# A change to a kernel

A Trainium2 kernel in raw Bass. Each change is traced through the code before it is run; then its result is given, and at the end why.

## The inputs

From the reference program:

~~~python
D_MODEL = 1024
BATCH = 1
SEQ = 256
DEPTH = 2
N_A = DEPTH // 2
N_B = DEPTH - N_A
CONV_WIDTH = 31
N_HEADS = 8
HEAD_DIM = 64
V_DIM = 2 * HEAD_DIM
QK_WIDTH = 2 * N_HEADS * HEAD_DIM
V_WIDTH = N_HEADS * V_DIM
N_BUCKETS = 32
MAX_DISTANCE = 128
Q_BLOCK = 128
N_EXPERTS = 16
N_GROUPS = 4
EXPERTS_PER_GROUP = N_EXPERTS // N_GROUPS
TOP_K = 2
D_EXPERT = 512
ALPHA = (2.0 * DEPTH) ** 0.25
BETA = (8.0 * DEPTH) ** -0.25
LN_EPS = 1e-5
DEPTH_2 = 1
ATTN_HEADS = 8
ATTN_KV_GROUPS = 2
IDX_HEADS = 4
IDX_DIM = 64
TOPK_MAX = 256
NUM_BUCKETS = 32
HGRN_HEADS = 4
HGRN_DIM = 128
HGRN_CHUNK = 64
CONV_W = 512
CONV_K = 3
D_FF = 4 * D_MODEL
ATTN_W = ATTN_HEADS * HEAD_DIM
KV_W = ATTN_KV_GROUPS * HEAD_DIM
HGRN_W = HGRN_HEADS * HGRN_DIM
N_BRANCH = 3
EPS = 1e-6
SPLITS = (ATTN_W, KV_W, KV_W,
          IDX_HEADS * IDX_DIM, IDX_DIM, IDX_HEADS,
          HGRN_W, HGRN_W, HGRN_W, HGRN_W,
          CONV_W, CONV_W, CONV_W,
          N_BRANCH * D_MODEL)
def setup_inputs(seed=0):
    out = dict(first_inputs(seed))
    for name, value in second_inputs(seed + 1).items():
        if name != "x":
            out[name + "_2"] = value
    return out
def setup_inputs(seed=0):
    import zlib
    import numpy as np
    out = dict(_drawn_inputs(seed))
    spreads = {}
    factors = {'b_subln_g': 2.743,
     'q_norm_g_2': 8.0,
     'k_norm_g_2': 8.0,
     'hgrn_norm_g_2': 8.0,
     'ln_mlp_g_2': 3.355}
    for name, (base, spread) in spreads.items():
        noise = np.random.default_rng([zlib.crc32(name.encode()), seed]).standard_normal(out[name].shape)
        drawn = base * np.exp(spread * noise) if base else spread * noise
        out[name] = __import__('jax').numpy.asarray(drawn.astype(out[name].dtype))
    for name, factor in factors.items():
        out[name] = (out[name] * factor).astype(out[name].dtype)
    return out
~~~

## The kernel

This version passes the check below. Parts that the changes do not touch are left out, as marked.

~~~python
from contextlib import ExitStack
import math
import concourse.bass as bass
from concourse import mybir
F32 = mybir.dt.float32
F32R = mybir.dt.float32r
I32 = mybir.dt.int32
ALU = mybir.AluOpType
ACT = mybir.ActivationFunctionType
AX = mybir.AxisListType.X
P = 128
D = 1024
T = 256
NT = T // P
KD = D // P
HALF = 512
RING = 3
BLK = 4096
# ... lines 19 to 24 stand in the diff
DVE_TAPS = len(DVE_CHUNKS) * CONV
STACK = 4
STRIP = P // STACK
STEPS = 8
PADDED = CONV - 1 + T + 2
REACH = T + STACK * (STEPS - 1)
HEADS = 8
HD = 64
VD = 128
EXPERTS = 16
GROUPS = 4
PER_GROUP = EXPERTS // GROUPS
# ... lines 37 to 40 left out
MOE_FIRST = ((0, 5, 6, 7, 1, 4, 2, 3), (4, 5, 6, 7, 0, 1, 2, 3))
ALPHA = (2.0 * LAYERS) ** 0.25
# ... lines 43 to 66 left out
def program(nc, a, out):
    ctx = ExitStack()
    with ctx:
# ... lines 70 to 72 left out
        def sem(name):
            if name not in sems:
                sems[name] = ctx.enter_context(nc.semaphore(name))
            return sems[name]
        ring = sb("ring", [P, RING, BLK])
        with nc.sbuf_tensor("tok_hi_r", [P, NT, D], F32) as tok_hi:
            pass
        xtok = sb("xtok", [P, NT, D])
        res = sb("res", [P, NT, D])
        rows, mhT_hi, mhT_lo = [], [], []
        for i in range(2):
            with nc.sbuf_tensor(f"rows{i}", [P, 2, D], F32) as gains:
                rows.append(gains)
            if i == 0:
                with nc.sbuf_tensor("tok_lo_r", [P, NT, D], F32) as tok_lo:
# ... lines 88 to 93 left out
        mean_w = sb("mean_w", [P, P])
        earlier = sb("earlier", [P, P])
# ... lines 96 to 101 left out
        eps_ln = sb("eps_ln", [P, 1])
# ... lines 103 to 113 left out
        with nc.sbuf_tensor("below_sel", [P, 3 * BLK], F32), nc.sbuf_tensor("sel_r", [P, 2, NT, 2 * P], F32) as sel_r, \
                nc.sbuf_tensor("selT_r", [P, 2, T], F32) as sel_T:
            pass
        O_AT = 7 * KD * T
        with nc.sbuf_tensor("below_o", [P, O_AT], F32), nc.sbuf_tensor("o_r", [P, 2, 4, T], F32) as o_r:
            pass
        arena = sb("arena", [P, ARENA])
        with nc.sbuf_tensor("wslots", [P, 2, BLK], F32) as wslots, nc.sbuf_tensor("moe_x", [P, 2, D], F32) as moe_x, \
                nc.sbuf_tensor("y_r", [P, 2, D], F32) as y_r:
# ... lines 123 to 125 left out
        with nc.sbuf_tensor("x_rep", [P, 3, STACK, REACH], F32) as x_rep:
# ... lines 127 to 141 left out
                                          **dict(zip(names, shape)))
                return view
            take.at = at
            return take
        def again_(first, *shape):
            return carve(first)(*shape)
        take = carve(0)
        sig = take(4, T)
        b2row = again_(take.at[0], D)
# ... lines 151 to 157 stand in the diff
        onehot = take(BIAS_LINE)
        params = take(2, P)
        wdw = take(CONV * KD)
        wcol = take(STEPS, KD, STACK)
        rep_first = take(2, STACK, REACH)
        assert take.at[0] <= 3 * BLK
        def shifted_rows(c):
            return rep_first[:, c - 2] if c < 4 else x_rep[:, c - 4] if c < 7 else rep_last[:, 0]
        def stacked(c):
            where = (rows[0][:, 0, :], rows[0][:, 1, :], rows[1][:, 0, :], rows[1][:, 1, :], res[:, 0, :], res[:, 1, :])
# ... lines 168 to 191 left out
        vtok = take(NT, D)
# ... lines 193 to 197 left out
        otok = take(NT, D)
        osq = take(D)
# ... lines 200 to 229 left out
        def again(first, *shape):
            return carve(first)(*shape)
# ... lines 232 to 243 left out
        yh = res[:, 0, :].rearrange("p (t n) -> p t n", t=NT)
        hgs = res[:, 1, :].rearrange("p (t n) -> p t n", t=NT)
        blockmask = sb("blockmask", [P, len(LEVELS), P])
        strips = sb("strips", [P, STRIP])
        mixed = res
# ... lines 249 to 292 left out
        mark = tiny(1)
# ... lines 294 to 303 left out
        def use(label, b):
            uses[label] = (b, count[b], 0)
            count[b] += 1
# ... lines 307 to 319 left out
        def bank(label):
            return banks[uses[label][0]]
        def claim(pe, label, i=0):
            if uses[label][1] or uses[label][2]:
                pe.wait_ge(bank_free[uses[label][0]], nth(label, i))
        def ready(eng, label, i=0):
            eng.wait_ge(bank_ready[uses[label][0]], nth(label, i) + 1)
        def freed(eng, label, i=0):
            eng.wait_ge(bank_free[uses[label][0]], nth(label, i) + 1)
        def full(ins, label):
            ins.then_inc(bank_ready[uses[label][0]], 1)
        def free(ins, label):
            ins.then_inc(bank_free[uses[label][0]], 1)
# ... lines 333 to 365 left out
        for half in range(2):
            for b, kind in ((0, "a"), (2, "g")):
                if (half, kind) == (0, "g"):
                    use("params", 4)
                if (half, kind) == (1, "a"):
                    use("taps", 6)
                    use("line", 7)
                for n in range(2):
                    use(("pw1", kind, half, n), 4 * half + b + n)
# ... lines 375 to 380 stand in the diff
                use(("bias", table, q), 4 + q)
        for half in range(2):
            for t in range(NT):
                use_lin(("pw2", half, t))
        use_transposes("ln0")
        use_moe(0)
        use_transposes("ln1")
        for g in range(2):
            for name, b in (("k", 2 * g), ("q", 2 - 2 * g), ("v", 2 * g)):
# ... lines 390 to 392 left out
        for u, (qt, h) in enumerate(units):
# ... lines 394 to 464 left out
        def add(label, src, cols, read, per=0, slot=None):
# ... lines 466 to 481 left out
        for half in range(2):
            for k, kind in enumerate(("a", "g")):
                add(("pw1", kind, half), wide(w1, k * D + half * HALF, HALF), HALF, ("pw1", kind, half, 1))
        for half in range(2):
            add(("pw2", half), wide(a["a_w_pw2"][0], half * HALF, HALF), HALF, ("pw2", half, NT - 1))
        FIRST_BEHIND = (("k", 0), "ikw")
        MOE_BLOCKS = [(kind, 2 * u + half) for u in range(PAIRS) for kind in ("gate", "up", "down") for half in range(2)]
# ... lines 489 to 567 left out
        def low(eng, ops, label, hb, i=0, pieces=1):
            eng.wait_ge(hi_made[hb], nth_split(label, i) + 1)
            first, later = split_before[label]
# ... lines 571 to 622 left out
        def _(sp):
            sp.dma_start(xtok[:], a["x"][0].rearrange("(t p) d -> p t d", p=P)).then_inc(sem("x_in"), 16)
            def load(label, src=None):
                b = blocks[label]
                if label == order[0]:
                    for hb, signal in enumerate((sem("first_half"), slot_landed[b["slot"]])):
# ... lines 629 to 632 left out
                if len(src.shape) == 4:
                    name, g = label
                    to = block(label).rearrange("p k (m n) -> p k m n", m=2)
                    for m, signal in enumerate((sem(f"{name}_half"), slot_landed[b["slot"]])):
# ... lines 637 to 646 left out
            def experts(l):
                first = [(MOE_BLOCKS[n][0], l, MOE_BLOCKS[n][1]) for n in MOE_FIRST[l]]
# ... lines 649 to 736 left out
            for t in range(NT):
                sp.wait_ge(sem("result"), t + 1)
                sp.dma_start(out[0, t * P:(t + 1) * P, :], res[:, t, :]).then_inc(sem("stored"), 16)
            sp.wait_ge(sem("stored"), 16 * NT)
        @blk.gpsimd
        def _(pool):
# ... lines 743 to 745 left out
            g.memset(mean_w[:], 1.0 / D).then_inc(sem("consts"), 1)
            g.memset(eps_ln[:], LN_EPS).then_inc(sem("consts"), 1)
# ... lines 748 to 822 left out
            pool.dma_start(bias1.rearrange("p h k -> p (h k)"), biases.ap()[:, 0, :]).then_inc(sem("bias"), 16)
# ... lines 824 to 827 left out
            pool.dma_start(bias2.rearrange("p h k -> p (h k)"), biases.ap()[:, 1, :]).then_inc(sem("bias"), 16)
# ... lines 829 to 845 left out
        def _(act):
# ... lines 847 to 853 left out
            def scaled(dst, src, c, gain, shift):
# ... lines 855 to 860 left out
                return s.activation(dst, src, ACT.Identity, scale=pcol[:, gain + c:gain + c + 1],
                                    bias=pcol[:, shift + c:shift + c + 1])
# ... lines 863 to 867 left out
            def permuted(name, t):
                act.wait_ge(sem(f"{name}_tok"), t + 1)
                copy(by_chunk(tok_hi[:])[:, t].bitcast(F32R), chunk_rows(res[:])[:, t]).then_inc(sem("tok_hi"), 1)
# ... lines 871 to 890 left out
            def root_ahead():
                s.activation(ahead[:, roots[0]:roots[0] + 1], eps_ln[:], ACT.Sqrt)
                roots[0] += 1
            roots = [0]
            def std(n, eps, ts=range(NT)):
                for t in ts:
                    act.wait_ge(sem(f"{n}_var"), t + 1)
                    s.activation(rstd[:, t, 0:1], mv[:, t, 1:2], ACT.Sqrt, bias=eps[:]).then_inc(sem(f"{n}_std"), 1)
# ... lines 899 to 922 left out
            def gate(half, units):
                for n in units:
# ... lines 925 to 929 left out
                    last = s.activation(sig[:, n, :], bank(from_)[:, n % 2 * T:n % 2 * T + T], ACT.Sigmoid,
                                        bias=pcol[:, c:c + 1])
                    if n % 2:
                        free(last, from_)
            def tapped(c):
                ready(act, ("tap", c))
                free(s.activation(conv[:, c, :], bank(("tap", c))[:, 0:T], ACT.Identity,
                                  bias=pcol[:, R_BDW + c:R_BDW + c + 1]), ("tap", c))
            gate(0, range(4))
            ready(act, "line")
            free(copy(line[0:2 * HEADS, :], bank("line")[0:2 * HEADS, :]), "line")
            freed(act, "line")
            act.dma_start(lines.ap(), line[0:2 * HEADS, :]).then_inc(sem("lines"), 16)
            highs(("pw1", "g", 1))
            gate(1, (0, 1))
# ... lines 945 to 951 stand in the diff
                for q in range(4):
# ... lines 953 to 964 stand in the diff
                    s.activation(conv[:, c, :], conv[:, c, :], ACT.Silu, scale=pcol[:, R_CLG + c:R_CLG + c + 1],
                                 bias=pcol[:, R_CLB + c:R_CLB + c + 1]).then_inc(sem("conv_silu"), 1)
                act.wait_ge(sem("conv_silu"), 2 * q + 2)
                c = slice(2 * q, 2 * q + 2)
                copy(x_hi[:, c, :].bitcast(F32R), conv[:, c, :]).then_inc(sem("conv_hi"), 1)
            biases_by_query(0)
            highs(("pw2", 1))
            biases_by_query(1)
            def experts(l):
# ... lines 974 to 1002 left out
                def over_copies(r, u, n):
# ... lines 1004 to 1007 left out
                    for half in range(2):
                        rows_ = slice(half * CAP, (half + 1) * CAP)
# ... lines 1010 to 1024 left out
            def router_tiles(name, product):
                std(name, eps_ln, (0,))
# ... lines 1027 to 1029 left out
                std(name, eps_ln, (1,))
                router_tile(name, 1, (0,))
                permuted(name, 1)
            router_tiles("ln0", ("pw2", 1, 1))
            experts(0)
            root_ahead()
            std("ln1", eps_ln)
# ... lines 1037 to 1043 left out
            def weights(u):
# ... lines 1045 to 1047 left out
                for m in range(2):
                    s.activation(prob[:, u % 2, m, 0:n], logit[:, u % 2, m, 0:n], ACT.Exp,
                                 bias=dneg[:, u % 2, m:m + 1], accum_out=dsum[:, m, u:u + 1])\
# ... lines 1051 to 1056 left out
            def head_squares(qt, g, heads):
                freed(act, ("o", qt, g))
                for h in heads:
# ... lines 1060 to 1062 left out
                    s.activation(osq[:, at * VD:(at + 1) * VD], otok[:, qt, at * VD:(at + 1) * VD], ACT.Square,
                                 accum_out=oms[:, qt, at:at + 1]).then_inc(sem("oms"), 1)
            def head_roots(g):
                act.wait_ge(sem("oms"), 8 * (g + 1))
                heads = slice(4 * g, 4 * g + 4)
                s.activation(ostd[:, :, heads], oms[:, :, heads], ACT.Sqrt, scale=1.0 / VD, bias=eps_ln[:])\
# ... lines 1069 to 1185 left out
            s.activation(qkstd, qkms, ACT.Sqrt, scale=1.0 / HD, bias=eps_rms[:]).then_inc(sem("qk_std"), 1)
# ... lines 1187 to 1198 left out
            s.activation(ez, ez, ACT.Ln, bias=one1[:]).then_inc(sem("hz"), 1)
# ... lines 1200 to 1211 left out
            def weights2(k):
# ... lines 1213 to 1215 left out
                for j in range(2):
                    s.activation(s2[:, k % 2, j, 0:n], s2[:, k % 2, j, 0:n], ACT.Exp,
                                 bias=aneg[:, k % 2, j:j + 1],
# ... lines 1219 to 1314 left out
        def _(pe):
            mm, tr = nc.tensor.matmul, nc.tensor.transpose
            def transposes(name, src):
                for b in range(4):
                    claim(pe, (name, b))
# ... lines 1320 to 1327 left out
            def warm(label, times, moving=masks, cols=HALF):
                claim(pe, label)
                for _ in range(times):
                    mm(bank(label)[:, 0:cols], ident[:], moving[:, 0:cols], start=True, stop=True)
            def split_product(label, units, w_moves, xh=x_hi, xl=x_lo, i=0, start=True, stop=True, between=None,
# ... lines 1333 to 1335 left out
                for at_, (hb, u) in enumerate(order):
# ... lines 1337 to 1350 left out
                    if hb == 0 and start and opens:
                        claim(pe, use_, i)
                    for n, (x_, w_) in enumerate(((xh, wh), (xl, wh), (xh, wl))):
                        if n == 2 and opening:
                            pe.wait_ge(lo_made[hb], nth_split(label, i) + 1)
                        for k in range(rows_):
                            xk = x_[:, hb * rows_ + k, xs].bitcast(F32R)
                            wk = w_[:, k, ws]
                            still, moving = (xk, wk) if w_moves else (wk, xk)
                            last = mm(bank(use_)[0:still.shape[1], at:at + cols], still, moving,
# ... lines 1361 to 1373 left out
            def linear_tok(name, label, cols=HALF, i=0, **more):
                whole = name if isinstance(name, tuple) else (name,)
                split_product(label, [((*whole, t), cols, slice(t * P, (t + 1) * P), slice(0, cols)) for t in range(NT)],
                              True, i=i, **more)
            def linear_T(name, label, n0=0, **more):
                split_product(label, [((name, n0 + n), T, slice(0, T), slice(n * P, (n + 1) * P)) for n in range(4)],
# ... lines 1380 to 1383 left out
            warm(("pw1", "a", 0, 0), 3, xtok[:, 0, 0:HALF])
            def pw1(kind, half, **more):
                split_product(("pw1", kind, half),
                              [(("pw1", kind, half, n // 2), T, slice(0, T), slice(n * P, (n + 1) * P), n % 2 * T, n % 2 == 0, n % 2 == 1)
# ... lines 1388 to 1392 left out
            claim(pe, "params")
# ... lines 1394 to 1397 left out
            claim(pe, "taps")
# ... lines 1399 to 1401 left out
            pe.wait_ge(sem("hpad0"), 3)
            for n in range(2):
                last = tr(bank("taps")[:, (2 + n) * P:(3 + n) * P], wstack[:, n, :], ident[:])
            full(last, "taps")
            pw1("g", 0)
            pe.wait_ge(sem("consts"), CONSTS)
            pe.wait_ge(sem("table_ahead"), 1)
            pe.wait_ge(sem("par_tables"), 16 * 3)
            claim(pe, "line")
# ... lines 1411 to 1419 stand in the diff
            def bias_lines(table):
                for q in range(4):
                    claim(pe, ("bias", table, q))
                    full(mm(bank(("bias", table, q))[:], reverse, shifted[:, table, q * HALF:(q + 1) * HALF],
                            start=True, stop=True), ("bias", table, q))
            claim(pe, "conv_mean")
            for n, c in enumerate(PE_CHUNKS):
                claim(pe, ("tap", c))
                pe.wait_ge(sem("stacked"), n + 1)
                pe.wait_ge(sem(f"moved{c % 3}"), 16 * STACK * (2 if c > 4 else 1))
                for q in range(STEPS):
                    for g in range(STACK):
# ... lines 1432 to 1453 stand in the diff
            linear_tok(("pw2", 1), ("pw2", 1), order=[(hb, t) for t in range(NT) for hb in range(2)])
            def norm_T(name, src=res, made="xhat", before=0):
                warm((name, 0), before)
                for b in range(1, 4):
                    claim(pe, (name, b))
                for t in range(NT):
                    pe.wait_ge(sem(f"{name}_{made}"), t + 1)
                    for b in range(4):
                        for c in (2 * b, 2 * b + 1):
# ... lines 1463 to 1466 left out
            def tile_T(name, t, src, made, before=0):
                if before:
                    warm((name, 2 * t), before)
                for half in range(2):
                    if not (before and half == 0):
                        claim(pe, (name, 2 * t + half))
# ... lines 1473 to 1478 left out
            def experts(l):
                n = f"ln{2 * l}"
                claim(pe, ("router", l))
                pe.wait_ge(sem("par_router"), 32)
                for t in range(NT):
                    tile_T(n, t, res, "tok", 0 if t else 2)
                    for k in range(KD):
                        if k % 4 == 0:
                            freed(pe, (n, 2 * t + k // 4))
                        last = mm(bank(("router", l))[:, t * EXPERTS:(t + 1) * EXPERTS], router_x[:, k, t * P:(t + 1) * P],
                                  rw[:, k, :], start=k == 0, stop=k == KD - 1)
                full(last, ("router", l))
                warm(("rank", l), 2)
                pe.wait_ge(sem("chosen"), l + 1)
                r = bank(("rank", l))
                mm(r[:, 0:16], earlier[:], chosen[:, 0, :], start=True, stop=True)
                mm(r[:, 16:32], ones[:], chosen[:, 0, :], start=True, stop=False)
                full(mm(r[:, 16:32], earlier[:], chosen[:, 1, :], start=False, stop=True), ("rank", l))
                claim(pe, ("totals", l))
                for t in range(NT):
                    last = mm(bank(("totals", l))[:, 0:EXPERTS], ones[:], chosen[:, t, :], start=t == 0, stop=t == NT - 1)
                full(last, ("totals", l))
                def pick(b, sel, gates_u):
                    for t in range(NT):
                        tr(b[:, t * P:(t + 1) * P], sel[:, t, :], ident[:])
                    for t in range(NT):
                        last = mm(b[:, T:T + 2], sel[:, t, :], gates_u(t), start=t == 0, stop=t == NT - 1)
                    return last
                def gather(b, sel, chunks, at_=lambda n, t: None):
                    width = sel.shape[2]
                    for i, c in enumerate(chunks):
                        for n, rows_ in enumerate((tok_hi, tok_lo)):
                            for t in range(NT):
                                at_(n, t)
                                last = mm(b[:, i * width:(i + 1) * width], rows_[:, t, c * P:(c + 1) * P].bitcast(F32R),
                                          sel[:, t, :].bitcast(F32R), start=(n, t) == (0, 0), stop=(n, t) == (1, NT - 1))
                    return last
                def pair_product(b, k_range, still, moving, at_k=lambda k: None):
                    for k in range(k_range):
                        at_k(k)
                        for half in range(2):
                            last = mm(b[half * CAP:(half + 1) * CAP, :], still(k)[:, half * CAP:(half + 1) * CAP],
                                      moving(half, k), start=k == 0, stop=k == k_range - 1)
                    return last
                def selected(u):
                    claim(pe, ("selT", l, u))
# ... lines 1525 to 1527 left out
                def gathered(q, r):
# ... lines 1529 to 1531 left out
                    claim(pe, ("xg", l, q, r))
# ... lines 1533 to 1535 left out
                def into(kind, u):
                    claim(pe, (kind, l, u))
# ... lines 1538 to 1542 left out
                def hidden_T(u):
                    claim(pe, ("hT", l, u))
# ... lines 1545 to 1548 left out
                def down(u):
# ... lines 1550 to 1552 left out
                    for h in range(2):
                        claim(pe, ("y", l, u, h))
# ... lines 1555 to 1791 left out
            def channels(name, **more):
# ... lines 1793 to 1966 left out
            def mlp(i, first=False, last_=False, arrives=None):
                def hidden(j, **more):
                    split_product(("mu", j), [(("mu", j, n // 2), T, slice(0, T), slice(n * P, (n + 1) * P), n % 2 * T,
# ... lines 1970 to 1972 left out
                for j in range(2):
                    pe.wait_ge(sem("mh_lo"), 4 * i + 2 * j + 2)
                    split_product(("md", j), [(("md", t, h), HALF, slice(t * P, (t + 1) * P), slice(h * HALF, (h + 1) * HALF))
                                              for t in range(NT) for h in range(2)], True, mhT_hi[j], mhT_lo[j], i,
                                  start=first and j == 0, stop=last_ and j == 1)
            mlp(0, first=True, arrives="rm1")
            with pe.Fori(1, 3) as i:
                mlp(i)
            mlp(3, last_=True)
        @blk.vector
        def _(dve):
            v = nc.vector
            chain = [0]
            def link(ins):
                chain[0] += 1
                ins.then_inc(sem("dve_chain"), 1)
                dve.wait_ge(sem("dve_chain"), chain[0])
# ... lines 1990 to 1995 left out
            def low_T(name, gain=None):
                for b in range(4):
                    low_Ts[0] += 1
                    dve.wait_ge(sem("x_hi"), low_Ts[0])
                    cs = slice(2 * b, 2 * b + 2)
                    if gain is None:
                        last = v.tensor_tensor(x_lo[:, cs, :].bitcast(F32R),
                                               bank((name, b))[:].rearrange("p (c t) -> p c t", c=2), x_hi[:, cs, :],
                                               ALU.subtract)
                    else:
                        for c in (2 * b, 2 * b + 1):
                            g_ = gain if gain == R_SUBG else gain + c
                            last = v.scalar_tensor_tensor(x_lo[:, c, :].bitcast(F32R),
                                                          bank((name, b))[:, c % 2 * T:c % 2 * T + T],
                                                          pcol[:, g_:g_ + 1], x_hi[:, c, :],
                                                          ALU.mult, ALU.subtract)
                    free(last, (name, b))
            def half_stats(t, h):
                return v.bn_stats(stats[:, t, h, :], res[:, t, h * HALF:(h + 1) * HALF])
# ... lines 2015 to 2017 left out
            def bcast(x, *shape):
                return x.broadcast_to([P, *shape])
# ... lines 2020 to 2033 left out
            def glu_done(half):
                dve.wait_ge(sem("glu"), 4 * half + 4)
                for n in range(2):
                    free(v.tensor_copy(marks[:, 2 * half + n:2 * half + n + 1], eps_ln[:]), ("pw1", "a", half, n))
            tapped, before = [0], {}
            def tap(c, j):
                if j == 0:
                    dve.wait_ge(sem("glu"), 4)
                    ins = v.tensor_scalar(conv[:, c, :], hpad[:, c, 0:T], wdw[:, c:c + 1], pcol[:, R_BDW + c:R_BDW + c + 1],
                                          ALU.mult, ALU.add)
                else:
                    dve.wait_ge(sem("conv_tap"), before[c])
                    ins = v.scalar_tensor_tensor(conv[:, c, :], hpad[:, c, j:j + T], wdw[:, j * KD + c:j * KD + c + 1],
                                                 conv[:, c, :], ALU.mult, ALU.add)
                ins.then_inc(sem("conv_tap"), 1)
                tapped[0] += 1
                before[c] = tapped[0]
# ... lines 2051 to 2056 left out
            for j in range(CONV):
                if j in LOW_AT:
                    low(dve, v, ("pw1", "g", 1), LOW_AT.index(j))
                if j in GLU_AT:
                    n = 2 * GLU_AT.index(j)
                    glu(1, n)
                    glu(1, n + 1)
                if j == GLU_AT[1] + 1:
                    glu_done(1)
                for c in DVE_CHUNKS:
                    tap(c, j)
# ... lines 2068 to 2084 stand in the diff
                v.tensor_tensor(x_lo[:, x, :].bitcast(F32R), conv[:, x, :], x_hi[:, x, :], ALU.subtract)\
                 .then_inc(sem("conv_lo"), 1)
            dve.wait_ge(sem("par_b2"), 16)
            v.scalar_tensor_tensor(res[:], xtok[:], ALPHA, bcast(b2row.unsqueeze(1), NT, D), ALU.mult, ALU.add)\
                .then_inc(sem("conv_over"), 1)
            dve.wait_ge(sem("conv_over"), 1)
            lows(("pw2", 1))
            dve.wait_ge(sem("par_gains"), 16 * 4)
            link(v.tensor_tensor(lamb[:, 0::2, :], lamb[:, 0::2, :], lamb[:, 1::2, :], ALU.mult))
            v.tensor_reduce(lam[:, 0:2], lamb[:, 0::2, :], AX, ALU.add).then_inc(sem("lam_dot"), 1)
            def tile_rows(n, t):
# ... lines 2096 to 2098 left out
                v.scalar_tensor_tensor(res[:, t, :], res[:, t, :], mv[:, t, 0:1], r[:, 0, :], ALU.subtract, ALU.mult)\
                    .then_inc(sem(f"{n}_xhat"), 1)
                dve.wait_ge(sem(f"{n}_std"), t + 1)
                link(v.reciprocal(rstd[:, t, 1:2], rstd[:, t, 0:1]))
                dve.wait_ge(sem(f"{n}_xhat"), t + 1)
                v.scalar_tensor_tensor(res[:, t, :], res[:, t, :], rstd[:, t, 1:2], r[:, 1, :], ALU.mult, ALU.add)\
                    .then_inc(sem(f"{n}_tok"), 1)
            def remainder(n, t):
                dve.wait_ge(sem(f"{n}_tok"), NT)
                dve.wait_ge(sem("tok_hi"), int(n[2:]) + t + 1)
                v.tensor_tensor(by_chunk(tok_lo[:])[:, t].bitcast(F32R), chunk_rows(res[:])[:, t], by_chunk(tok_hi[:])[:, t],
                                ALU.subtract).then_inc(sem("tok_lo"), 1)
            for half in range(2):
                for t in range(NT):
                    ready(dve, ("pw2", half, t))
                    r = res[:, t, half * HALF:(half + 1) * HALF]
                    free(v.tensor_tensor(r, r, bank(("pw2", half, t))[:], ALU.add), ("pw2", half, t))
                    freed(dve, ("pw2", half, t))
# ... lines 2117 to 2120 left out
            def layer_norm_tok(n):
# ... lines 2122 to 2127 left out
                for t in range(NT):
                    dve.wait_ge(sem(f"{n}_var"), t + 1)
                    v.scalar_tensor_tensor(xtok[:, t, :], res[:, t, :], mv[:, t, 0:1], r[:, 0, :], ALU.subtract, ALU.mult)\
                        .then_inc(sem(f"{n}_xhat"), 1)
                for t in range(NT):
                    dve.wait_ge(sem(f"{n}_std"), t + 1)
                    link(v.reciprocal(rstd[:, t, 1:2], rstd[:, t, 0:1]))
# ... lines 2135 to 2137 left out
            def rms_norm(n):
                for t in range(NT):
                    dve.wait_ge(sem(f"{n}_std"), t + 1)
                    link(v.reciprocal(rstd[:, t, 1:2], rstd[:, t, 0:1]))
                    v.tensor_scalar(res[:, t, :], xtok[:, t, :], rstd[:, t, 1:2], None, ALU.mult)\
                        .then_inc(sem(f"{n}_xhat"), 1)
            def experts(l):
# ... lines 2145 to 2148 left out
                link(v.tensor_tensor(sel.rearrange("p (t g) e -> p t (g e)", t=NT), aff,
                                     bcast(rbias[:].unsqueeze(1), NT, EXPERTS), ALU.add))
                se = bcast(sel.unsqueeze(3), NG, PER_GROUP, PER_GROUP)
                sj = bcast(sel.unsqueeze(2), NG, PER_GROUP, PER_GROUP)
                v.tensor_tensor(beats, sj, se, ALU.is_gt)
                link(v.tensor_tensor(ties, sj, se, ALU.is_equal))
                link(v.tensor_tensor(ties, ties, bcast(lower_e[:].unsqueeze(1), NG, PER_GROUP, PER_GROUP), ALU.mult))
# ... lines 2156 to 2161 left out
                for t in range(NT):
                    ins = v.scalar_tensor_tensor(gkey[:, t, :], gscore[:, t, :], gbest[:, t:t + 1], first_g[:],
                                                 ALU.is_equal, ALU.mult)
                link(ins)
                link(v.tensor_reduce(in_group[:, :, 0], gkey, AX, ALU.max))
                for t in range(NT):
                    g_ = slice(t * GROUPS, (t + 1) * GROUPS)
                    ins = v.scalar_tensor_tensor(place[:, g_, :], bcast(gkey[:, t, :].unsqueeze(2), GROUPS, PER_GROUP),
                                                 in_group[:, t, 0:1], keep[:, g_, :], ALU.is_equal, ALU.mult)
                ins.then_inc(sem("chosen"), 1)
# ... lines 2172 to 2175 left out
                link(v.reciprocal(gsum, gsum))
                v.tensor_tensor(gates16, gates16, bcast(gsum.unsqueeze(2), NT, EXPERTS), ALU.mult)\
# ... lines 2178 to 2182 left out
                def select(q, t):
                    return v.tensor_tensor(sel_r[:, q % 2, t, :].rearrange("p (e n) -> p e n", e=4).bitcast(F32R),
                                           bcast(iota[:].unsqueeze(1), 4, CAP),
                                           bcast(rank1[:, t, 4 * q:4 * q + 4].unsqueeze(2), 4, CAP), ALU.is_equal)
                def select_pair(u):
                    places = iota[:].unsqueeze(1).unsqueeze(1)
# ... lines 2189 to 2218 left out
                def scattered(u):
                    for t in range(NT):
                        for h in range(2):
# ... lines 2222 to 2224 left out
                            if u == 0:
                                ins = v.scalar_tensor_tensor(res[:, t, cols], res[:, t, cols], ALPHA, b, ALU.mult, ALU.add)
                            else:
                                ins = v.tensor_tensor(res[:, t, cols], res[:, t, cols], b, ALU.add)
# ... lines 2229 to 2323 left out
            def heads_norm(g, ts, root):
# ... lines 2325 to 2327 left out
                for t in range(ts.start, ts.stop):
                    o = otok[:, t, g * HALF:(g + 1) * HALF].rearrange("p (h d) -> p h d", h=4)
                    v.tensor_tensor(o, o, bcast(oms[:, t, heads].unsqueeze(2), 4, VD), ALU.mult).then_inc(sem("onorm"), 1)
# ... lines 2331 to 2345 left out
            dve.wait_ge(sem("bias"), 16)
# ... lines 2347 to 2437 left out
            for qt in range(NT):
# ... lines 2439 to 2443 left out
                for hh in range(1, IDX_HEADS):
                    ins = v.scalar_tensor_tensor(acc, relus[:, hh, 0:n], iws[:, qt, hh:hh + 1], acc, ALU.mult, ALU.add)
                    if hh < IDX_HEADS - 1:
                        link(ins)
                ins.then_inc(sem("isc"), 1)
            for t in range(NT):
# ... lines 2450 to 2454 left out
                ins = v.tensor_reduce(qkms[:, t, 8:10], asq[:, 0:P].rearrange("p (h d) -> p h d", h=2), AX, ALU.add)
                if t == 0:
                    link(ins)
            ins.then_inc(sem("qk_ms"), 1)
# ... lines 2459 to 2469 left out
            for t in range(NT):
# ... lines 2471 to 2475 left out
                for twice in range(2):
                    ins = v.tensor_tensor(kd[:, t, :, twice * HD:(twice + 1) * HD], o, bcast(kg[:].unsqueeze(1), 2, HD),
                                          ALU.mult)
            ins.then_inc(sem("qk_norm"), 1)
# ... lines 2480 to 2482 left out
            def logits2(k):
# ... lines 2484 to 2486 left out
                if k == 0:
                    dve.wait_ge(sem("bias"), 32)
# ... lines 2489 to 2525 left out
            def short_conv(n):
# ... lines 2527 to 2532 left out
                elif n < 5:
                    c = n - 1
                    tap = [pcol[:, R_CW2 + j * 4 + c:R_CW2 + j * 4 + c + 1] for j in range(3)]
# ... lines 2536 to 2544 left out
            v.tensor_copy(mark, eps_ln[:]).then_inc(sem("hqk"), 1)
            def masked_in(n):
                for t in range(NT):
# ... lines 2548 to 2553 left out
                    if n:
                        ins = v.tensor_tensor(attT[:, t], attT[:, t], masked, ALU.add)
                        if n == len(LEVELS):
                            ins.then_inc(sem("att"), 1)
# ... lines 2558 to 2560 left out
            def decayed(n, b):
# ... lines 2562 to 2566 left out
                if b > CHUNK:
                    ins = v.tensor_copy(e_[:, :, half:], g_[:, :, half:])
                else:
                    ins = v.tensor_tensor(e_[:, :, half:], g_[:, :, half:], mid, ALU.subtract)
                ins.then_inc(sem("hdiff"), 1)
# ... lines 2572 to 2588 left out
            v.tensor_tensor(x_lo[:, 0:4, :].bitcast(F32R), yaT, x_hi[:, 0:4, :], ALU.subtract).then_inc(sem("ya_lo"), 1)
# ... lines 2590 to 2609 left out
            def gated(br, t):
                for h in range(2):
# ... lines 2612 to 2618 left out
                    elif br == 1:
                        ins = v.tensor_tensor(mixed[:, t, h * HALF:(h + 1) * HALF], gates[:, h, t, :], g_, ALU.add)
                        if (t, h) == (NT - 1, 1):
                            ins.then_inc(sem("mixed"), 1)
# ... lines 2623 to 2625 left out
            v.tensor_tensor(x_lo[:, 4:8, :].bitcast(F32R), ycT, x_hi[:, 4:8, :], ALU.subtract).then_inc(sem("yc_lo"), 1)
# ... lines 2627 to 2643 left out
            for h in range(2):
                if h:
                    low(dve, v, ("mu", 0), 0, 0)
                for t in range(NT):
# ... lines 2648 to 2650 left out
                    if h:
                        freed(dve, ("out", h, t))
                        v.tensor_copy(mark, eps_ln[:]).then_inc(sem("mixed_in"), 1)
# ... lines 2654 to 2656 left out
            def mlp(i, following):
                def squared(j):
                    for b in range(2):
                        r = mr[:, j, 2 * b:2 * b + 2, :]
                        dve.wait_ge(sem("mh"), 4 * i + 2 * j + b + 1)
                        free(v.tensor_tensor(mh[:, j, 2 * b:2 * b + 2, :], r, r, ALU.mult), ("mu", j, b))
                def hidden_low(j):
                    for b in range(2):
                        freed(dve, ("mu", j, b), i)
                        dve.wait_ge(sem("mh_hi"), 4 * i + 2 * j + b + 1)
                        cs = slice(2 * b, 2 * b + 2)
                        v.tensor_tensor(mhT_lo[j][:, cs, :].bitcast(F32R), mh[:, j, cs, :], mhT_hi[j][:, cs, :],
                                        ALU.subtract).then_inc(sem("mh_lo"), 1)
# ... lines 2670 to 2682 left out
            for t in range(NT):
                for h in range(2):
                    cols = slice(h * HALF, (h + 1) * HALF)
                    ins = v.tensor_tensor(res[:, t, cols], xtok[:, t, cols], bank(("md", t, h))[:], ALU.add)
                ins.then_inc(sem("result"), 1)
# ... lines 2688 to 2692 left out
def bucket_onehot():
    import numpy as np
    n_buckets, exact, far = 32, 16, 128
# ... lines 2696 to 2717 left out
~~~

## The check

Each version is built for the chip and then run in the instruction-level simulator with its race detector on. The run must end, and the outputs must be finite and agree with the reference within bounds. A version can fail by a data race, a semaphore race, a deadlock, NaN or inf, wrong values, a read of memory that it has not written, or a refusal by the build. The simulator fills memory that was never written with NaN and refuses most reads of bytes that still belong to an earlier tile.

## Change 1, to the kernel above

~~~diff
--- before.py
+++ after.py
@@ -19,6 +19,7 @@
 LAYERS = 2
 CONV = 31
 DVE_CHUNKS = (0, 1)
+SHIFT_BY = -D / (6 * P)
 PE_CHUNKS = (2, 3, 4, 5, 6, 7)
 LOW_AT = (3, 7)
 GLU_AT = (12, 19)
@@ -151,7 +152,11 @@
         rep_last = take(1, STACK, REACH)
         hpad = take(KD, PADDED)
         conv = take(KD, T)
-        squares = res[:].rearrange("p t (a n) -> p (t a) n", n=T)
+        def squares(c):
+            if c == 4:
+                return x_rep[:, 0, 0:2, 0:T]
+            by_four = res[:, c // 6, :].rearrange("p (a n) -> p a n", n=T)
+            return by_four[:, c % 6:c % 6 + 2, :]
         cstd = take(2, T)
         wst = take(2, P)
         wstack = take(2, P)
@@ -375,6 +380,7 @@
         for n, c in enumerate(PE_CHUNKS):
             use(("tap", c), n)
         use("conv_mean", 6)
+        use("conv_rest", 3)
         use("conv_var", 7)
         for table in range(2):
             for q in range(4):
@@ -945,7 +951,7 @@
             high(("pw2", 0), 0)
             gate(1, (2, 3))
             high(("pw2", 0), 1)
-            for c in PE_CHUNKS:
+            for c in PE_CHUNKS[:-1]:
                 tapped(c)
             root_ahead()
             def biases_by_query(table):
@@ -953,12 +959,18 @@
                     ready(act, ("bias", table, q))
                     free(copy(shifted[:, table, q * HALF:(q + 1) * HALF], bank(("bias", table, q))[:]),
                          ("bias", table, q))
-            for q in range(4):
-                act.wait_ge(sem("conv_centred"), q + 1)
-                s.activation(squares[:, 2 * q:2 * q + 2, :], conv[:, 2 * q:2 * q + 2, :], ACT.Square)\
-                 .then_inc(sem("conv_sq"), 1)
-            ready(act, "conv_var")
-            free(s.activation(cstd[:, 0, :], bank("conv_var")[:, 0:T], ACT.Sqrt, bias=eps_ln[:]), "conv_var")
+            def squared(n, c, cs):
+                act.wait_ge(sem("conv_centred"), n)
+                s.activation(squares(c)[:, 0:cs, :], conv[:, c:c + cs, :], ACT.Square).then_inc(sem("conv_sq"), 1)
+            for q in range(3):
+                squared(q + 1, 2 * q, 2)
+            tapped(PE_CHUNKS[-1])
+            for c in (6, 7):
+                squared(c - 2, c, 1)
+            ready(act, "conv_rest")
+            s.activation(squares(0)[:, 0, :], bank("conv_rest")[:, 0:T], ACT.Square).then_inc(sem("conv_sq"), 1)
+            freed(act, "conv_var")
+            s.activation(cstd[:, 1, :], cstd[:, 0, :], ACT.Sqrt, bias=eps_ln[:]).then_inc(sem("conv_std"), 1)
             for q in range(4):
                 act.wait_ge(sem("conv_normal"), q + 1)
                 for c in (2 * q, 2 * q + 1):
@@ -1411,9 +1423,9 @@
             full(mm(bank("line")[0:2 * HEADS, :], tables[:], onehot[0:33, :], start=True, stop=True), "line")
             pw1("a", 1)
             pw1("g", 1, order=[(hb, 2 * m + n) for m in range(2) for hb in range(2) for n in range(2)])
-            def over_channels(name, src, channels, first=False, last_=False):
+            def over_channels(name, still, src, channels, first=False, last_=False):
                 for k in channels:
-                    ins = mm(bank(name)[:, 0:T], mean_w[:], src[:, k, :], start=first and k == channels[0],
+                    ins = mm(bank(name)[:, 0:T], still[:], src[:, k, :], start=first and k == channels[0],
                              stop=last_ and k == channels[-1])
                 if last_:
                     full(ins, name)
@@ -1432,22 +1444,28 @@
                         last = mm(bank(("tap", c))[g * STRIP:(g + 1) * STRIP, 0:T], stacked(c)[:, q, g, :],
                                   shifted_rows(c)[:, g, STACK * q:STACK * q + T], start=q == 0, stop=q == STEPS - 1)
                 full(last, ("tap", c))
-                if n:
-                    freed(pe, ("tap", PE_CHUNKS[n - 1]))
-                    over_channels("conv_mean", conv, (PE_CHUNKS[n - 1],), first=n == 1)
-            pe.wait_ge(sem("conv_tap"), DVE_TAPS)
-            over_channels("conv_mean", conv, DVE_CHUNKS)
-            freed(pe, ("tap", PE_CHUNKS[-1]))
-            over_channels("conv_mean", conv, PE_CHUNKS[-1:], last_=True)
+                if 2 <= c - 1 < 6:
+                    freed(pe, ("tap", c - 1))
+                    over_channels("conv_mean", mean_w, conv, (c - 1,), first=c == 3)
+                if c == 6:
+                    pe.wait_ge(sem("conv_tap"), DVE_TAPS)
+                    over_channels("conv_mean", mean_w, conv, DVE_CHUNKS, last_=True)
             claim(pe, "conv_var")
-            for q in range(4):
+            for q in range(3):
                 pe.wait_ge(sem("conv_sq"), q + 1)
-                over_channels("conv_var", squares, (2 * q, 2 * q + 1), first=q == 0, last_=q == 3)
+                over_channels("conv_var", mean_w, squares(2 * q), (0, 1), first=q == 0)
+            claim(pe, "conv_rest")
+            for n, c in enumerate((6, 7)):
+                pe.wait_ge(sem("conv_centred"), n + 4)
+                over_channels("conv_rest", mean_w, conv, (c,), first=not n, last_=bool(n))
+            for n, c in enumerate((6, 7)):
+                pe.wait_ge(sem("conv_sq"), n + 4)
+                over_channels("conv_var", mean_w, squares(6), (n,), last_=bool(n))
             pe.wait_ge(sem("reverse"), 2)
             pe.wait_ge(sem("shifted"), 32)
             bias_lines(0)
             pe.wait_ge(sem("mask"), 3 * len(LEVELS))
-            warm(("pw2", 0, 0), 4)
+            warm(("pw2", 0, 0), 2)
             pe.wait_ge(sem("conv_lo"), 2)
             linear_tok(("pw2", 0), ("pw2", 0), between=lambda: pe.wait_ge(sem("conv_lo"), 4))
             bias_lines(1)
@@ -2068,17 +2086,39 @@
             low(dve, v, ("pw2", 0), 0)
             low(dve, v, ("pw2", 0), 1)
             ready(dve, "conv_mean")
-            for q in range(4):
+            for x in (slice(0, 2), slice(2, 4), slice(4, 6), slice(6, 7), slice(7, 8)):
+                if x.start >= 6:
+                    freed(dve, ("tap", x.start))
+                m = bcast(bank("conv_mean")[:, 0:T].unsqueeze(1), x.stop - x.start, T)
+                v.scalar_tensor_tensor(conv[:, x, :], m, SHIFT_BY, conv[:, x, :], ALU.mult, ALU.add)\
+                 .then_inc(sem("conv_centred"), 1)
+            dve.wait_ge(sem("conv_centred"), 5)
+            free(v.tensor_copy(mark, eps_ln[:]), "conv_mean")
+            ready(dve, "conv_rest")
+            def exact(q):
                 x = conv[:, 2 * q:2 * q + 2, :]
-                ins = v.tensor_tensor(x, x, bcast(bank("conv_mean")[:, 0:T].unsqueeze(1), 2, T), ALU.subtract)
-                ins.then_inc(sem("conv_centred"), 1)
-            dve.wait_ge(sem("conv_centred"), 4)
-            free(v.tensor_copy(mark, eps_ln[:]), "conv_mean")
-            freed(dve, "conv_var")
-            link(v.reciprocal(cstd[:, 1, :], cstd[:, 0, :]))
-            for q in range(4):
+                dve.wait_ge(sem("conv_sq"), q + 1 + (q == 3))
+                ins = v.tensor_tensor(x, x, bcast(bank("conv_rest")[:, 0:T].unsqueeze(1), 2, T), ALU.subtract)
+                ins.then_inc(sem("conv_exact"), 1)
+            def normal(q):
                 x = conv[:, 2 * q:2 * q + 2, :]
-                v.tensor_tensor(x, x, bcast(cstd[:, 1:2, :], 2, T), ALU.mult).then_inc(sem("conv_normal"), 1)
+                dve.wait_ge(sem("conv_exact"), q + 1)
+                v.tensor_tensor(x, x, bcast(cstd[:, 0:1, :], 2, T), ALU.mult).then_inc(sem("conv_normal"), 1)
+            dve.wait_ge(sem("conv_sq"), 6)
+            exact(0)
+            ready(dve, "conv_var")
+            free(v.tensor_tensor(cstd[:, 0, :], bank("conv_var")[:, 0:T], squares(0)[:, 0, :], ALU.subtract), "conv_var")
+            exact(1)
+            dve.wait_ge(sem("conv_std"), 1)
+            link(v.reciprocal(cstd[:, 0, :], cstd[:, 1, :]))
+            normal(0)
+            exact(2)
+            normal(1)
+            exact(3)
+            dve.wait_ge(sem("conv_exact"), 4)
+            free(v.tensor_copy(mark, eps_ln[:]), "conv_rest")
+            normal(2)
+            normal(3)
             for q in range(4):
                 dve.wait_ge(sem("conv_hi"), q + 1)
                 x = slice(2 * q, 2 * q + 2)
~~~

### Trace

1. Hunks in order.
 - A constant `SHIFT_BY = -D / (6 * P)`.
 - `squares` becomes a function over `res` and `x_rep[:, 0]`.
 - A new PSUM use, `conv_rest`, in bank 3.
 - ACT: `tapped(7)` moves later, squares become five plus one of `conv_rest`, and the root goes from `cstd[:, 0]` to `cstd[:, 1]` with new `conv_std`.
 - PE: `over_channels` takes a stationary operand. `conv_mean` covers chunks 2..5, 0, 1. `conv_rest` covers 6, 7. `conv_var` is split, and one warm-up count changes.
 - DVE: shift, then `exact` and `normal` with new `conv_exact`.

2. The arithmetic. `mean_w` holds 1/1024 and `SHIFT_BY` is -1024/768 = -4/3. `conv_mean` is the sum of six chunks over 1024, so `m * SHIFT_BY + conv` subtracts the mean of those 768 channels. The shifted six chunks then sum to zero, so `conv_rest`, the sum of shifted 6 and 7 over 1024, is the remaining mean of all channels. `conv_var` is the mean shifted square, and DVE subtracts `conv_rest` squared. That is the true variance; `exact` removes the remaining mean. The values are right.

3. The PE tap loop. `2 <= c - 1 < 6`: c=2 does nothing; c=3 adds chunk 2 with start; c=4, 5, 6 add 3, 4, 5; c=6 then waits `conv_tap` and adds 0 and 1, stopping on 1. c=7 adds nothing. One start and one stop in bank 6, while taps go to banks 0..5. Chunks 2..5 each follow `freed(pe, ("tap", c - 1))`.

4. Can the early `conv_tap` wait, before tap 7, deadlock? The printed DVE tap loop waits on `glu`, `low` and its own taps. `gate(1, ...)` and the `high` calls precede ACT's taps, and PE has already issued `pw1("g", 1)`. None of these needs tap 7. ACT's `tapped(2)`..`tapped(6)` need only taps already issued.

5. Banks. Taps 2..7 hold banks 0..5, so bank 3 was tap 5's. `claim(pe, "conv_rest")` waits for its free, given by ACT in `tapped(5)`. `conv_rest` is freed by the second `mark` copy, after `conv_exact` reaches 4. `conv_mean` is freed after `conv_centred` 5, and `conv_var` once, by DVE's subtraction. ACT no longer frees bank 7 for that use, so the counts stay one per use. Bias lines claim banks 4..7 behind tap 6, tap 7, `conv_mean` and `conv_var`.

6. `conv_centred` rises to 5. ACT waits 1, 2, 3, then `c - 2` = 4, 5; PE waits 4 and 5. `conv_sq` rises 1, 2, 3 for pairs, 4 and 5 for chunks 6 and 7, 6 for the square of `conv_rest`. PE waits 1, 2, 3, 4, 5; DVE waits 6. Each semaphore has a single incrementing engine in the printed lines.

7. The cross-engine cycle by hand. DVE shifts 0:2, 2:4, 4:6 once `conv_mean` is ready, then waits tap 6's free (already given) and tap 7's. ACT gives tap 7's after three squares, needing only `conv_centred` 3. DVE reaches 5; PE makes `conv_rest`; ACT squares 6, 7 and then `conv_rest`, reaching 6. PE fills `conv_var` on `conv_sq` 5; DVE does `exact(0)`, the subtraction, `exact(1)`, and waits `conv_std`. ACT's root waits only for the subtraction's free. The chain ends.

8. Shapes of `squares`. `res[:, 0]` gives four blocks of 256: c=0 takes blocks 0:2, c=2 takes 2:4. c=4 would overrun and is diverted to `x_rep[:, 0, 0:2, 0:T]`, legal since `REACH` is 284. c=6 takes blocks 0:2 of `res[:, 1]`; `squares(7)` takes 1:3, whose first block is block 1. PE reads `squares(6)` indices 0 and 1, the same bytes.

9. Does a square land on stacked tap weights? `where` puts chunk 6 in `res[:, 0]` and chunk 7 in `res[:, 1]`. `squares(0)` and `squares(2)` follow `conv_centred`, which follows the full on `conv_mean`, issued after tap 6's matmuls. The Trainium skill's tensor engine page says matmuls complete in program order, so tap 6 has been read. `squares(6)` follows `tapped(7)`, which waits for tap 7 itself.

10. `x_rep[:, 0]` is chunk 4's rows by `x_rep[:, c - 4]`; taps 5 and 6 use indices 1 and 2. Tap 4 has finished by the reasoning of step 9, and `moved1` was awaited before it. `x_rep` may overlie `wslots`: could a weight DMA reach those bytes between ACT's square and PE's read? The allocation lines between and SP's gate for those slots are left out, so this stays unresolved and no failure is drawn from it.

11. `squares(0)[:, 0, :]` is reused for the square of `conv_rest`. PE read the old block in `conv_var` q=0, before the `conv_rest` matmuls. ACT's `ready(act, "conv_rest")` therefore comes after that read. DVE reads it after `conv_sq` 6. The later overwrite of `res` by `xtok * ALPHA` follows `ready(dve, "conv_var")`, hence PE's last read of `squares(6)`.

12. PSUM collisions. ACT reads bank 3 for its square; DVE's `exact(0)` waits `conv_sq` 6 first. PE's remaining writes then go to bank 7, and DVE reads that only when full. Bank 6 is read by DVE alone after its full.

13. Same-engine hazards on DVE. The shift reads DVE's own taps, complete through PE's `conv_tap` wait and `conv_mean` ready. `exact` follows `conv_centred` 5, `normal(q)` follows `conv_exact` q+1, and the reciprocal is linked. ACT's reading of `cstd[:, 0]` is closed by `conv_std` before the reciprocal overwrites it.

14. Are the removed PE frees for taps 6 and 7 missed? PE now reads chunks 6 and 7 only after `conv_centred` 4 and 5, which follow `freed(dve, ("tap", x.start))`. The old `freed(dve, "conv_var")` is replaced by `conv_std`.

15. Operand legality. The shift has one PSUM tensor and an immediate, and the subtractions one PSUM and one SBUF input, within the Trainium skill's limit of one PSUM tensor input. ACT reads PSUM and writes fp32 SBUF. The smaller warm-up still starts and stops each matmul.

16. Weighing. No printed line yields a fault: counts, banks and in-place updates close. The riskiest new access is the square into `x_rep[:, 0]`, closed against tap 4 by the `conv_mean` full; only the unseen slot gate could expose it to a load. A pass is forecast, with a data race there as the residue.

Verdict before the run: it passes the check (chance of passing: 77 in 100).

### Result

The version passed the check. It also gave the right result on a Trainium2 chip.

## Why change 1 passed

A near version failed with a data race:

~~~text
PsumBankConflict: PSUM bank conflict (core 0): DVE READ(bank3) and the earlier Activation READ(bank3) both use PSUM bank 3, partitions 0-31, and nothing orders them: the earlier instruction is Activation instruction #59 and engine DVE is only synchronized with Activation instructions through #56.
Prior Instruction I-1011 : ACT Activation wait:S[bank3_ready]>=3 out=[dt.float32@res_set:[[2048, 128], [1, 256]]] in=[dt.float32@bank3_set:[[512, 128], [1, 256]], 0, 1, 0] func=ActivationFunctionType.Square  update:S[conv_sq]++1
[cut]
~~~

From that version to this one:

~~~diff
--- before.py
+++ after.py
@@ -2105,7 +2105,7 @@
                 dve.wait_ge(sem("conv_exact"), q + 1)
                 v.tensor_tensor(x, x, bcast(cstd[:, 0:1, :], 2, T), ALU.mult).then_inc(sem("conv_normal"), 1)
+            dve.wait_ge(sem("conv_sq"), 6)
             exact(0)
             ready(dve, "conv_var")
-            dve.wait_ge(sem("conv_sq"), 6)
             free(v.tensor_tensor(cstd[:, 0, :], bank("conv_var")[:, 0:T], squares(0)[:, 0, :], ALU.subtract), "conv_var")
             exact(1)
~~~

The version holds because ACT's read of `bank("conv_rest")` is ordered before DVE's first read of it. ACT's `Square` waits `ready(act, "conv_rest")`, and DVE waits the same `conv_rest` readiness, so readiness alone lets both read bank 3 at once. The line that separates them is `dve.wait_ge(sem("conv_sq"), 6)` before `exact(0)`. Five squares of chunks raise `conv_sq` to 5; only the `conv_rest` square makes it 6. The wait inside `exact(0)` asks for 1.

In the near version the same wait stood below `ready(dve, "conv_var")`, after `exact(0)`. Its message names I-1011, a `Square` from `bank3_set` waiting `S[bank3_ready]>=3` and updating `conv_sq`: this is ACT's `conv_rest` read. DVE's instruction is not named in the part of the message shown; it is likely `exact(0)`, the only bank 3 read ahead of the misplaced wait. The message puts that `Square` at #59 and DVE's knowledge at #56. Counting back over the squares of chunks 7 and 6, #56 is likely `tapped(7)`, whose free DVE waits on.

The rule is in the message and in the Trainium skill's PSUM page: two engines on one bank and quadrant collide, reads against reads included. This version gave the right result on a chip; no chip run of the near version is shown.

The trace in hindsight. The forecast was right. Step 12 decided it: "DVE's `exact(0)` waits `conv_sq` 6 first", with step 6's count of six increments, of which only the last is the `conv_rest` square. Step 16 named the square into `x_rep[:, 0]` as riskiest; the near run shows that the bank 3 pair was the tighter place, and step 12 had already closed it. Step 10 left the weight slot gate open because its lines are left out; the passing run reports no race there. Step 9 also relied on the left-out body of `stacked` for which rows of `where` chunks 6 and 7 take.

To carry over. When two engines come to read the same PSUM bank and quadrant after one producer, check that the first reader's read is ordered before the other engine's first read, for example by a wait on a semaphore raised by the first reader's own instruction, because the producer's ready signal releases both.
